# A change to a kernel

A Trainium2 kernel in raw Bass. Each change is traced through the code before it is run; then its result is given, and at the end why.

## The inputs

From the reference program:

~~~python
D_MODEL = 1024
BATCH = 1
SEQ = 1024
DEPTH = 2
DEC_BATCH = 8
DEC_SEQ = 8
PAST_LEN = 2048
PAGE_SIZE = 128
N_A = DEPTH // 2
N_B = DEPTH - N_A
D_RNN = D_MODEL
N_LRU_BLOCKS = 4
LRU_BW = D_RNN // N_LRU_BLOCKS
CONV_W = 4
C_GATE = 8.0
N_HEADS = 16
N_KV_HEADS = 4
HEAD_DIM = 64
GROUP = N_HEADS // N_KV_HEADS
WINDOW = 128
ATTN_BLOCK = WINDOW
N_BUCKETS = 32
MAX_DISTANCE = 128
D_FF = 3 * D_MODEL
FFN_CONV_W = 3
EPS = 1e-6
NEG_INF = -1e30
kernel_name = "yoco_rglru_swa_sink_convffn_step"
~~~

The reference program's inputs, by name, type and shape:

~~~text
x_prompt: float32 [1, 1024, 1024]
x_sample: float32 [8, 8, 1024]
state_lru_h: float32 [1, 8, 1024]
state_lru_conv: float32 [1, 8, 3, 1024]
state_ffn_conv: float32 [2, 8, 2, 3072]
cache_k_win: float32 [8, 128, 4, 64]
cache_v_win: float32 [8, 128, 4, 64]
a_norm: float32 [1, 1024]
a_w_in: float32 [1, 1024, 2048]
a_conv_w: float32 [1, 4, 1024]
a_conv_b: float32 [1, 1024]
a_gate_r_w: float32 [1, 4, 256, 256]
a_gate_r_b: float32 [1, 1024]
a_gate_i_w: float32 [1, 4, 256, 256]
a_gate_i_b: float32 [1, 1024]
a_lambda: float32 [1, 1024]
a_w_out: float32 [1, 1024, 1024]
kv_norm: float32 [1024]
w_kv: float32 [1024, 512]
b_kv: float32 [512]
k_norm: float32 [64]
b_norm: float32 [1, 1024]
w_q: float32 [1, 1024, 1024]
b_q: float32 [1, 1024]
q_norm: float32 [1, 64]
sinks: float32 [1, 16]
w_o: float32 [1, 1024, 1024]
b_o: float32 [1, 1024]
rel_bias: float32 [32, 16]
f_norm: float32 [2, 1024]
f_w_up: float32 [2, 1024, 6144]
f_conv_w: float32 [2, 3, 3072]
f_conv_b: float32 [2, 3072]
f_w_down: float32 [2, 3072, 1024]
~~~

## The kernel

This version passes the check below. Parts that the changes do not touch are left out, as marked.

~~~python
from contextlib import ExitStack
import numpy as np
import concourse.bass as bass
from concourse import mybir
P = 128
F32 = mybir.dt.float32
F32R = mybir.dt.float32r
ACT = mybir.ActivationFunctionType
ALU = mybir.AluOpType
AX_X = mybir.AxisListType.X
ds = bass.ds
D = 1024
SEQ = 1024
DEC_B = 8
DEC_T = 8
NS = DEC_B * DEC_T
T = SEQ + NS
KD = D // P
LRU_BLOCKS = 4
CONV_W = 4
# ... lines 21 to 25 left out
HD = 64
WIN = 128
# ... lines 28 to 38 left out
N_A = 0
N_OUT = N_A + 4 * LRU_BLOCKS
N_F0 = N_OUT + KD // 2
N_KV = N_F0 + NFB * (FB + KD // 2)
N_Q = N_KV + 2
N_O = N_Q + KD // 2
N_F1 = N_O + KD // 2
N_END = N_F1 + NFB * (FB + KD // 2)
(C_ANORM, C_CONVW, C_CONVB, C_RB, C_IB, C_LAM, C_KVN, C_BN, C_FN, C_BO, C_BQ, C_BKV, C_SCONV, C_SH) = \
# ... lines 48 to 51 left out
KB = WIN + 1
# ... lines 53 to 59 left out
        self.eng, self.sem, self.at = eng, sem, 0
    def mark(self, ins):
        ins.then_inc(self.sem, 1)
        self.at = self.at + 1
    def settle(self):
        self.eng.wait_ge(self.sem, self.at)
def wait(eng, sem, value):
    if not isinstance(value, int) or value > 0:
        eng.wait_ge(sem, value)
def build(nc, A):
    with ExitStack() as ctx:
        def sem(name):
            return ctx.enter_context(nc.semaphore(name))
        base = (nc.sbuf_base + 63) // 64 * 64
        top = [base]
        def at(name, shape, dt, offset):
            return nc.alloc_sbuf_tensor_at(name, shape, dt, offset=offset)
        def take(name, shape, dt):
            offset = top[0]
            top[0] += (int(np.prod(shape[1:])) * 4 + 31) // 32 * 32
            return at(name, shape, dt, offset)
# ... lines 81 to 83 left out
        reg_c = top[0]
        sc4 = take("sc4", [P, 4, T], F32R)
        reg_b = top[0]
        sb = take("sb", [P, 2 * FB, T], F32R)
        reg_end = top[0]
        raw = [take(f"raw{s}", [P, KD * P], F32) for s in range(2)]
        whi = [take(f"whi{s}", [P, KD * P], F32R) for s in range(2)]
        wlo = [take(f"wlo{s}", [P, KD * P], F32R) for s in range(2)]
        convin = take("convin", [P, 1120], F32)
        y = take("y", [P, T], F32)
        rstd = take("rstd", [P, T], F32)
# ... lines 95 to 98 left out
        fcol = take("fcol", [P, FT, NFROW], F32)
        fstash = take("fstash", [P, FT, 2 + 2 * DEC_B], F32)
        ident = take("ident", [P, P], F32)
        ones = take("ones", [P, P], F32)
        blockones = take("blockones", [P, P], F32)
        epst = take("epst", [P, 1], F32)
# ... lines 105 to 111 stand in the diff
        assert top[0] <= nc.sbuf_usable_end, top[0]
        def split_of(big):
            return ([big[:, k, :] for k in range(FB)] + [sc4[:, k, :] for k in range(2)],
                    [big[:, FB + k, :] for k in range(FB)] + [sc4[:, 2 + k, :] for k in range(2)])
        split_a, split_b = split_of(sa), split_of(sb)
# ... lines 117 to 122 stand in the diff
        qz = at("qz", [P, KD, T], F32, reg_a)
# ... lines 124 to 130 stand in the diff
        vp = at("vp", [P, NB - 1, 256], F32, top[0])
        ck = take("ck", [P, DEC_B, 256], F32)
        kct = take("kct", [P, 2, DEC_B * WIN], F32)
        cv = take("cv", [P, DEC_B, 256], F32)
        vnew = take("vnew", [DEC_T, DEC_B, 256], F32)
        pb = [take("pb0", [P, 4, 2 * WIN], F32), take("pb1", [P, 4, 2 * WIN], F32),
# ... lines 137 to 145 left out
        raw_ready = [sem(f"raw_ready{s}") for s in range(2)]
        hi_ready = [sem(f"hi_ready{s}") for s in range(2)]
        lo_ready = [sem(f"lo_ready{s}") for s in range(2)]
        bank_ready = [sem(f"bank_ready{b}") for b in range(6)]
        bank_free = [sem(f"bank_free{b}") for b in range(6)]
        rows_in = [sem(f"rows_in{i}") for i in range(9)]
# ... lines 152 to 170 left out
        kv_biased = sem("kv_biased")
        sp_exp = sem("sp_exp")
        sp_ready = sem("sp_ready")
        hist_ready = sem("hist_ready")
# ... lines 175 to 184 stand in the diff
        root_ready = sem("root_ready")
        scan_done = sem("scan_done")
        hlast_done = sem("hlast_done")
        z_ready = sem("z_ready")
        z_hi = sem("z_hi")
        z_lo = sem("z_lo")
        z_lo_pool = sem("z_lo_pool")
# ... lines 192 to 236 left out
        def chunk(c):
            return ds(CHUNKS[c][0], CHUNKS[c][1])
        def bank(b, c):
            return ps[:, b, 0:CHUNKS[c][1]]
        def sp_view(buf, hist):
            w = SEQ + hist
            return buf[:, 0:w], buf[:, w:w + DEC_B * (DEC_T + hist)].rearrange("p (b t) -> p b t", b=DEC_B)
        def gate_tiles(c, m):
# ... lines 245 to 252 stand in the diff
            return ap.rearrange("p (b t) -> p b t", b=DEC_B)
        def w_cols(w, col):
            return w.rearrange("(k p) n -> p k n", p=P)[:, :, ds(col, P)]
# ... lines 256 to 260 left out
        SET_BANK = [0, 1, 2, 3, 4, 5] + [0, 1, 2, 3, 4, 5] + [0, 1] + [2, 1, 4, 5, 2, 1] + [6, 7]
# ... lines 262 to 266 left out
        def lo_base(u):
            return 0 if u == 0 else 3 * KD + 3 * KD // 2 * (u - 1)
        def lo_base_pool(u):
# ... lines 270 to 275 stand in the diff
                return y[:, ds((i % 2) * 384, w)]
            return convin[:, ds(8 + (i % 2) * 384, w)]
        def root_buffer(i):
            return rstd if i >= 3 and i % 2 == 1 else convin
# ... lines 280 to 365 left out
        def _(eng):
            def token_rows(tt):
                if tt < 8:
                    src, dst = A["x_prompt"][0, tt * P:(tt + 1) * P, :], xrows[:, tt, :]
                else:
                    src, dst = A["x_sample"].rearrange("b t d -> (b t) d"), xrows[0:NS, 8, :]
                eng.dma_start(dst, src).then_inc(rows_in[tt], 16)
            def parameter_rows():
# ... lines 374 to 377 left out
                count = 0
# ... lines 379 to 382 left out
                for e in range(2):
                    for a in range(2):
                        dst = prow[14:15, a * 512:a * 512 + 512].rearrange("o (j e d) -> o j e d", j=4, e=2)[:, :, e, :]
                        eng.dma_start(dst, bq[:, a, e, :, :]).then_inc(prm_in, 16)
# ... lines 387 to 391 left out
                assert count == N_PRM, count
            def load(n, s, src, cols):
                if not isinstance(n, int):
                    n = eng.snap(eng.to_reg(n))
                    eng.wait_ge(rows_in[0], 16)
                wait(eng, lo_ready[s], n)
                eng.dma_start(raw[s][:, 0:cols].rearrange("p (k n) -> p k n", n=P), src).then_inc(raw_ready[s], 16)
# ... lines 399 to 415 stand in the diff
            conv_loads(0)
            for tt in range(6, 9):
                token_rows(tt)
            count = 0
            for layer in range(2):
                o = 20 * layer
                for r, src in ((0, A["f_conv_w"][layer]), (3, A["f_conv_b"][layer:layer + 1, :]),
# ... lines 423 to 434 left out
            with nc.allow_non_contiguous_dma(reason="a few single elements"):
                eng.dma_start(sinkb[:, :], bass.AP(A["sinks"].tensor, 0, [[0, P], [1, HEADS]])).then_inc(sink_in, 16)
# ... lines 437 to 532 left out
        def _(pe):
            pe.wait_ge(const_ready, 4)
            def set_up(first, end):
                for m in range(first, end):
# ... lines 537 to 552 left out
                    else:
                        _, tt, h = job
                        w = P if tt < 8 else NS
                        pe.wait_ge(rows_in[tt], 16)
                        for i in range(4):
                            k = 4 * h + i
# ... lines 559 to 572 stand in the diff
                last.then_inc(bank_ready[3 * s + c], 1)
            def unit(n, s, nk, m, before=None, stats_of=None):
                pe.wait_ge(hi_ready[s], n + 1)
                pe.wait_ge(lo_ready[s], n + 1)
                def stats_between(c, k):
                    if (c, k) == (1, nk - 2):
                        stats(stats_of, 0)
                for c in range(3):
                    piece(n, s, c, nk, m, before if stats_of is None else stats_between)
            def split_done(p, v=None):
                def before(c, k):
# ... lines 584 to 627 left out
            def normed(u):
                def before(c, k):
# ... lines 630 to 640 left out
            xc_split = ([xchi[:, k, :] for k in range(2)], [xclo[:, k, :] for k in range(2)])
            def lru_block(c, first=False):
                if first:
                    first_pair(0, split_a, 0, 0)
# ... lines 645 to 656 stand in the diff
            def z_split(base_count):
                def before(c, k):
# ... lines 659 to 676 stand in the diff
                            pe.matmul(out, whi[s][:, w], zlo, start=False, stop=False)
                            last = pe.matmul(out, wlo[s][:, w], zhi, start=False, stop=(k == KD - 1))
                        if ks[0] > 0:
                            last.then_inc(bank_ready[3 * s + c], 1)
            with pe.Fori(1, KD // 2 - 1) as i:
                for s in range(2):
                    unit(N_OUT + i, s, KD, split_a)
# ... lines 684 to 854 left out
            def values(p):
# ... lines 856 to 861 left out
                if b < NB:
                    for h in range(0 if b > 0 else 1, 2):
                        for e in range(2):
                            h0, col = HD * e, ds((2 * a + e) * HD, HD)
# ... lines 866 to 868 left out
                else:
                    pe.wait_ge(cache_gap, 2)
                    pe.wait_ge(vnew_in, 16 * DEC_B)
                    for r in range(DEC_B):
                        c0 = 32 * r
                        for new in range(2):
                            for e in range(2):
                                h0, col, pt = HD * e, ds((2 * a + e) * HD, HD), pt_buffer(2 * p + e)
# ... lines 877 to 884 left out
            for p in range(NPAIR):
                transposes(2 * p)
                if p >= 1:
                    values(p - 1)
                if p + 2 < NPAIR:
                    scores(p + 2)
# ... lines 891 to 897 stand in the diff
                    unit(N_O + i, s, KD, split_b)
            for s in range(2):
                unit(N_F1 - 1, s, KD, split_b, stats_of=3 if s == 1 else None)
            ffn(1, N_F1, split_a, sb, 2, 3)
# ... lines 902 to 904 left out
            for b in range(6):
                pe.wait_ge(bank_free[b], N_END)
# ... lines 907 to 916 left out
        def _(act):
            def set_up(first, end):
                for m in range(first, end, 2):
                    act.wait_ge(tr_ready, m + 1)
                    view, dst = job_out(setup[m], SET_BANK[m])
                    act.activation(dst, view, ACT.Copy).then_inc(tr_act, 1)
            def prep(n, s, cols, phase=""):
# ... lines 924 to 929 stand in the diff
            def square(v, k, c):
                act.wait_ge(sq_added, sq_base(v) + 3 * k + c - 2)
                act.activation(t1[:, chunk(c)], x[:, k, chunk(c)], ACT.Square).then_inc(sq_done, 1)
            def root(v, c):
                act.wait_ge(stat_ready, 3 * v + c + 1)
                act.activation(rstd[:, chunk(c)], bank(6 + c % 2, c), ACT.Sqrt, bias=epst[:, 0:1])\
                   .then_inc(stat_sqrt, 1)
            def norm_hi(u, v, chunks, m, between=None):
                for c in chunks:
                    for k in range(KD):
                        act.wait_ge(xn_mult, 24 * u + 8 * c + k + 1)
                        act.activation(m[0][k][:, chunk(c)], norm_buffer(u, 8 * c + k), ACT.Copy).then_inc(xn_hi, 1)
# ... lines 942 to 975 left out
            act.activation(spt[:, 1, :], spt[:, 0, :], ACT.Exp, scale=-1.0).then_inc(sp_exp, 1)
            def evac_conv(s, n, hist, convs, stashes):
                gp, gs = sp_view(convin, hist)
                wait(act, conv_done, convs)
                wait(act, stash_done, stashes)
                for c in range(3):
                    act.wait_ge(bank_ready[3 * s + c], n + 1)
                    lo, w = CHUNKS[c]
                    b = 3 * s + c
                    if c == 2:
                        act.activation(gs[:, :, hist:], requests(ps[:, b, SEQ - lo:w]), ACT.Copy)
                        w = SEQ - lo
                    act.activation(gp[:, hist + lo:hist + lo + w], ps[:, b, 0:w], ACT.Copy).then_inc(bank_free[b], 1)
            def lru_block(c, last):
# ... lines 990 to 1002 stand in the diff
                        apart()
# ... lines 1004 to 1037 stand in the diff
            lru_block(LRU_BLOCKS - 1, True)
            for k in range(KD - 2, KD):
                act.wait_ge(z_ready, k + 1)
                act.activation(split_a[0][k], z[:, k, :], ACT.Copy).then_inc(z_hi, 1)
            def squared(n, i, v, s, c):
                act.wait_ge(bank_free[3 * s + c], n + 1)
# ... lines 1044 to 1047 left out
            def residual(n, i, v, gain, big, last_cols, phase):
                for s in range(2):
                    for c in range(3):
                        squared(n, i, v, s, c)
                    kt = 2 * i + s
# ... lines 1053 to 1055 left out
            def last_residual(n, v, gain, m, last_cols, phase):
                i = KD // 2 - 1
                def highs(c):
                    for k in range(KD - 2, KD):
                        act.activation(m[0][k][:, chunk(c)], x[:, k, chunk(c)], ACT.Copy, scale=pcol[:, k, gain:gain + 1])\
                           .then_inc(xs_hi, 1)
# ... lines 1062 to 1245 left out
            for m in range(len(ends)):
                if m % 2 == 0:
                    act.wait_ge(tr_ready, NSET + m + 1)
                    view, dst = end_out(m)
                    act.activation(dst, view, ACT.Copy).then_inc(tr_act, 1)
            act.wait_ge(states_out, 16 * 8)
        @block.vector
        def _(dve):
# ... lines 1254 to 1260 left out
            def set_up(first, end):
                for m in range(first + 1, end, 2):
                    dve.wait_ge(tr_ready, m + 1)
                    view, dst = job_out(setup[m], SET_BANK[m])
                    dve.tensor_copy(dst, view).then_inc(tr_dve, 1)
            def prep(n, s, cols):
# ... lines 1267 to 1272 stand in the diff
            def norm(u, gain, v, chunks, m, between=None):
                if len(chunks) > 1:
                    for c in chunks:
# ... lines 1276 to 1303 left out
            def squares_in(c):
# ... lines 1305 to 1309 left out
                for k in range(SQ_ACT[c], KD):
                    seq.mark(dve.tensor_tensor(part if k > SQ_ACT[c] else total, x[:, k, chunk(c)], x[:, k, chunk(c)], ALU.mult))
                    seq.settle()
                    if k > SQ_ACT[c]:
                        ins = dve.tensor_tensor(total, total, part, ALU.add)
# ... lines 1315 to 1371 left out
            def conv(taps, hist, w, b, hists, free_banks, n, before):
                gp, gs = sp_view(convin, hist)
                before()
                for bk in free_banks:
                    dve.wait_ge(bank_free[bk], n + 1)
                dve.wait_ge(hist_ready, hists)
                yp, ys = y[:, 0:SEQ], requests(y[:, SEQ:T])
                for i in range(taps):
                    t = taps - 1 - i
                    for o, g, m in ((yp, gp[:, t:t + SEQ], "p"), (ys, gs[:, :, t:t + DEC_T], "s")):
                        if i == 0:
                            ins = dve.tensor_scalar(o, g, w(t), b, ALU.mult, ALU.add)
                        else:
                            ins = dve.scalar_tensor_tensor(o, g, w(t), o, ALU.mult, ALU.add)
                        if i < taps - 1:
                            seq.mark(ins)
                        else:
                            ins.then_inc(conv_done, 1)
                    if i < taps - 1:
                        seq.settle()
            def lru_block(c, last, start):
                seq.at = start
                for s in range(2):
# ... lines 1395 to 1440 stand in the diff
            lru_block(LRU_BLOCKS - 1, True, start + (LRU_BLOCKS - 1) * per)
# ... lines 1442 to 1449 stand in the diff
                dve.wait_ge(bank_ready[b], n + 1)
                xt = x[:, ds(2 * i + s, 1), chunk(c)].rearrange("p o t -> p (o t)")
                if bias_col is None:
                    ins = dve.tensor_tensor(xt, bank(b, c), xt, ALU.add)
                else:
                    ins = dve.scalar_tensor_tensor(xt, bank(b, c), pcol[:, ds(2 * i + s, 1), bias_col], xt,
                                                   ALU.add, ALU.add)
                ins.then_inc(bank_free[b], 1)
            def residual(n, i, next_cols, bias_col=None, last=False, low=None):
                for s in range(2):
# ... lines 1460 to 1463 left out
                    if low:
                        p, gain, big = low
                        kt = 2 * i + s
                        dve.wait_ge(bank_free[3 * s + 2], n + 1)
                        dve.wait_ge(xs_hi, xs_tiles(p) + kt + 1)
# ... lines 1469 to 1471 left out
            def last_residual(n, v, p, gain, m, next_cols, bias_col=None):
                i = KD // 2 - 1
                def lows(c):
                    for k in range(KD - 2, KD):
                        dve.wait_ge(xs_hi, xs_tiles(p) + FB + 2 * c + k - (KD - 2) + 1)
                        dve.wait_ge(bank_free[3 + c], n + 1)
                        dve.scalar_tensor_tensor(m[1][k][:, chunk(c)], x[:, k, chunk(c)], pcol[:, k, gain:gain + 1],
                                                 m[0][k][:, chunk(c)].bitcast(F32), ALU.mult, ALU.subtract)\
                           .then_inc(xs_lo, 1)
# ... lines 1481 to 1672 left out
            def take_out(p):
# ... lines 1674 to 1676 left out
                if b < NB:
                    dst = qz[:, 4 * a:4 * a + 4, b * WIN:(b + 1) * WIN]
                    dve.tensor_copy(dst, src.rearrange("p (j q) -> p j q", j=4)).then_inc(o_copied, 1)
                else:
                    dst = qz[:, 4 * a:4 * a + 4, SEQ:T].rearrange("p j (r t) -> p j r t", r=DEC_B)
                    dve.tensor_copy(dst, src[:, 0:32 * DEC_B].rearrange("p (r j t) -> p j r t", r=DEC_B, j=4))\
                       .then_inc(o_copied, 1)
            def request_queries(a):
                src = qz[:, 4 * a:4 * a + 4, SEQ:T].rearrange("p j (r t) -> p r j t", r=DEC_B)
                dst = convin[:, 256 * a:256 * a + 256].rearrange("p (r j t) -> p r j t", r=DEC_B, j=4)
# ... lines 1687 to 1694 left out
            def last_query_tile(i):
                t = 2 + KD - 1
                if i == 1:
                    seq.settle()
                    dve.scalar_tensor_tensor(qz[:, KD - 1, :], qz[:, KD - 1, :], qkn[:, 0:1], root_buffer(t)[:, 0:T],
                                             ALU.mult, ALU.mult).then_inc(hnorm, 1)
# ... lines 1701 to 1703 left out
            for n in range(NSTEP + 3):
# ... lines 1705 to 1709 left out
                    after_exp(n - 1)
                if n < 5:
                    last_query_tile(n)
                if 3 <= n < NSTEP + 3:
# ... lines 1714 to 1720 stand in the diff
            last_residual(N_F1 - 1, 3, 2, C_FN + 1, split_a, KD * P, bias_col=C_BO)
            ffn(1, N_F1)
            for m in range(len(ends)):
                if m % 2 == 1:
                    dve.wait_ge(tr_ready, NSET + m + 1)
                    view, dst = end_out(m)
                    dve.tensor_copy(dst, view).then_inc(tr_dve, 1)
        @block.gpsimd
        def _(pool):
# ... lines 1730 to 1734 left out
            def add(v, k, c):
                pool.wait_ge(sq_done, sq_base(v) + 3 * k + c + 1)
                pool.wait_ge(sq_added, sq_base(v) + 3 * k + c - 2)
                pool.tensor_tensor(t2[:, chunk(c)], t2[:, chunk(c)], t1[:, chunk(c)], ALU.add).then_inc(sq_added, 1)
# ... lines 1739 to 1758 left out
            for i, (c, k) in enumerate((c, k) for c in range(3) for k in range(SQ_ACT[c])):
# ... lines 1760 to 1763 left out
                else:
                    pool.wait_ge(sq_added, i)
                    pool.tensor_tensor(t2[:, chunk(c)], t2[:, chunk(c)], t, ALU.add).then_inc(sq_added, 1)
            pool.wait_ge(tr_act, n_set_act)
            pool.wait_ge(tr_dve, n_set_dve)
            def history(hist, src, convs, stashes):
                _, gs = sp_view(convin, hist)
                wait(pool, conv_done, convs)
                wait(pool, stash_done, stashes)
                pool.tensor_copy(gs[:, :, 0:hist], src.rearrange("p o (b w) -> p (o b) w", b=DEC_B))\
                    .then_inc(hist_ready, 1)
            def new_state(hist, dst_p, dst_s, b, n):
                gp, gs = sp_view(convin, hist)
                pool.wait_ge(bank_free[b], n + 1)
                pool.tensor_copy(dst_p, gp[:, SEQ:SEQ + hist].rearrange("p (o w) -> p o w", o=1))
                pool.tensor_copy(dst_s.rearrange("p o (b w) -> p (o b) w", b=DEC_B), gs[:, :, DEC_T:])\
                    .then_inc(stash_done, 1)
            def lru_block(c, last):
                for s in range(2):
                    kt = 2 * c + s
                    history(3, pcol[:, ds(kt, 1), C_SCONV:C_SCONV + 24], 2 * kt, kt)
# ... lines 1785 to 1799 stand in the diff
                    pool.tensor_copy(lstash[:, ds(kt, 1), 24:32].rearrange("p o b -> p (o b)"),
                                     requests(h[:, SEQ:T])[:, :, DEC_T - 1]).then_inc(hlast_done, 1)
            lru_block(0, False)
# ... lines 1803 to 1805 left out
            def ffn(layer):
                base = layer * FT
                with pool.Fori(0, FT) as f:
# ... lines 1809 to 1812 left out
                    pool.wait_ge(conv_done, 2 * (KD + g) + 2)
                    pool.tensor_copy(fstash[:, ds(f, 1), 0:2], gp[:, SEQ:SEQ + 2].rearrange("p (o w) -> p o w", o=1))
                    pool.tensor_copy(fstash[:, ds(f, 1), 2:18].rearrange("p o (b w) -> p (o b) w", b=DEC_B),
                                     gs[:, :, DEC_T:]).then_inc(stash_done, 1)
            pool.wait_ge(z_ready, KD)
            pool.wait_ge(hlast_done, KD)
# ... lines 1819 to 1827 left out
            for i in range(NSTEP):
# ... lines 1829 to 1831 left out
                if b < NB:
                    w = pb[i % NPB][:, :, (0 if b > 0 else WIN):]
                else:
# ... lines 1835 to 1841 stand in the diff
            pool.wait_ge(fst_cp, STATE0[1])
            ffn(1)
def onehot_strip():
# ... lines 1845 to 1860 left out
def kernel(**inputs):
# ... lines 1862 to 1866 left out
    arrays, A = {}, {}
    for name, a in [*inputs.items(), ("onehot", onehot_strip())]:
        a = _np.ascontiguousarray(a)
        arrays[f"in_{name}"] = a
        A[name] = nc.dram_tensor(f"in_{name}", a.shape, _mybir.dt.from_np(a.dtype), kind="ExternalInput").ap()
    for name, shape in _OUTS:
        A[name] = nc.dram_tensor(f"out_{name}", shape, _mybir.dt.float32, kind="ExternalOutput").ap()
# ... lines 1874 to 1876 left out
~~~

## The check

Each version is built for the chip and then run in the instruction-level simulator with its race detector on. The run must end, and the outputs must be finite and agree with the reference within bounds. A version can fail by a data race, a semaphore race, a deadlock, NaN or inf, wrong values, a read of memory that it has not written, or a refusal by the build. The simulator fills memory that was never written with NaN and refuses most reads of bytes that still belong to an earlier tile.

## Change 1, to the kernel above

~~~diff
--- before.py
+++ after.py
@@ -105,7 +105,7 @@
         qkn = take("qkn", [P, 2], F32)
         sp = take("sp", [P, 2, KD], F32)
         spt = take("spt", [P, 4, KD], F32)
-        h0a = take("h0a", [P, DEC_B], F32)
+        h0a = take("h0a", [P, 2, DEC_B], F32)
         sinkb = take("sinkb", [P, HEADS], F32)
         sinks_s = take("sinks_s", [P, KV_HEADS], F32)
         stat = take("stat", [P, 3, 4 * NPB], F32)
@@ -117,6 +117,7 @@
         z = at("z", [P, KD, T], F32, reg_b)
         xchi = at("xchi", [P, 2, T], F32R, reg_b + KD * T * 4)
         xclo = at("xclo", [P, 2, T], F32R, reg_b + (KD + 2) * T * 4)
+        xcf = at("xcf", [P, 4, T], F32, reg_b + KD * T * 4)
         xrows = at("xrows", [P, 9, D], F32, reg_b)
         prow = xrows[NS:NS + NPROW, 8, :]
         frow = at("frow", [NFROW, D_FF], F32, reg_b + 9 * D * 4)
@@ -124,7 +125,6 @@
         kf = at("kf", [P, 2, KT], F32, reg_a + KD * T * 4)
         reg_v = reg_a + KD * T * 4 + 2 * KT * 4
         vt = at("vt", [P, NB, 256], F32, reg_v)
-        tlast = at("tlast", [P, 2, T], F32, reg_c + 2 * T * 4)
         top[0] = reg_c
         bias = take("bias", [P, HEADS, 2 * WIN], F32)
         sbias = take("sbias", [P, KV_HEADS, LS], F32)
@@ -175,10 +175,12 @@
         conv_done = sem("conv_done")
         stash_done = sem("stash_done")
         gelu_done = sem("gelu_done")
+        branch_done = sem("branch_done")
         hhi_done = sem("hhi_done")
         hlo_done = sem("hlo_done")
         xc_hi = sem("xc_hi")
         xc_lo = sem("xc_lo")
+        xc_again = sem("xc_again")
         tanh_done = sem("tanh_done")
         a_ready = sem("a_ready")
         one_a2 = sem("one_a2")
@@ -245,8 +247,12 @@
             if m == 0:
                 return t1[:, :], t2[:, :]
             if isinstance(c, int) and c == LRU_BLOCKS - 1:
-                return tlast[:, 0, :], tlast[:, 1, :]
+                return convin[:, 8:8 + T], rstd[:, :]
             return tuple(z[:, ds(2 * c + 2 + i, 1), :].rearrange("p o t -> p (o t)") for i in range(2))
+        def block_input(m):
+            return (xcf[:, 0, :], y[:, :])[m]
+        def root_scratch(m):
+            return xcf[:, 2 + m, :]
         def blocks(ap):
             return ap.rearrange("p (b c) -> p b c", c=KB)
         def requests(ap):
@@ -270,6 +276,14 @@
             return 3 * KD // 2 * (u - 1)
         def xs_tiles(p):
             return 12 * p
+        Z_DVE = 3
+        Z_LO_PARTS = 2 * Z_DVE
+        Z_HI = 3 * (KD - 2) + 2
+        Z_LO = Z_LO_PARTS + 2
+        def z_split_by(c, k):
+            if c < 2 and k < Z_DVE:
+                return z_lo, Z_DVE * c + k + 1
+            return z_lo_pool, (KD - 2 - Z_DVE) * c + k + 1 - (Z_DVE if c < 2 else 0)
         def norm_buffer(u, i):
             w = CHUNKS[i // KD][1]
             if u == 0 or i % 4 < 2:
@@ -399,17 +413,24 @@
             w_in, w_out = A["a_w_in"][0], A["a_w_out"][0]
             def gate_w(w, c, m):
                 return w[0][ds(c, 1), :, m * P:(m + 1) * P].rearrange("a (k p) n -> p (a k) n", p=P)
+            def gate_load(n, s, w, c):
+                if not isinstance(n, int):
+                    n = eng.snap(eng.to_reg(n))
+                    eng.wait_ge(rows_in[0], 16)
+                wait(eng, lo_ready[s], n)
+                for m in range(2):
+                    dst = raw[s][:, 2 * P * m:2 * P * (m + 1)].rearrange("p (k n) -> p k n", n=P)
+                    eng.dma_start(dst, gate_w(w, c, m)).then_inc(raw_ready[s], 16)
             def conv_loads(c):
                 for s in range(2):
                     load(4 * c, s, w_cols(w_in, D + c * 256 + s * P), KD * P)
             def lru_loads(c):
                 if not isinstance(c, int):
                     conv_loads(c)
-                for s in range(2):
-                    load(4 * c + 1, s, w_cols(w_in, c * 256 + s * P), KD * P)
-                for m in range(2):
-                    load(4 * c + 2 + m, 0, gate_w(A["a_gate_r_w"], c, m), 2 * P)
-                    load(4 * c + 2 + m, 1, gate_w(A["a_gate_i_w"], c, m), 2 * P)
+                load(4 * c + 1, 0, w_cols(w_in, c * 256), KD * P)
+                gate_load(4 * c + 1, 1, A["a_gate_r_w"], c)
+                gate_load(4 * c + 2, 0, A["a_gate_i_w"], c)
+                load(4 * c + 3, 1, w_cols(w_in, c * 256 + P), KD * P)
             for tt in range(6):
                 token_rows(tt)
             parameter_rows()
@@ -559,14 +580,14 @@
                             last = pe.transpose(ps[:, bk, i * w:(i + 1) * w], xrows[0:w, tt, k * P:(k + 1) * P],
                                                 ident[0:w, 0:w])
                     last.then_inc(tr_ready, 1)
-            def piece(n, s, c, nk, m, before=None):
+            def piece(n, s, c, nk, m, before=None, k0=0):
                 wait(pe, bank_free[3 * s + c], n)
                 out = bank(3 * s + c, c)
                 mhi, mlo = m
                 for k in range(nk):
                     if before:
                         before(c, k)
-                    w = ds(k * P, P)
+                    w = ds((k0 + k) * P, P)
                     pe.matmul(out, whi[s][:, w], mhi[k][:, chunk(c)], start=(k == 0), stop=False)
                     pe.matmul(out, whi[s][:, w], mlo[k][:, chunk(c)], start=False, stop=False)
                     last = pe.matmul(out, wlo[s][:, w], mhi[k][:, chunk(c)], start=False, stop=(k == nk - 1))
@@ -645,12 +666,16 @@
                 else:
                     for s in range(2):
                         unit(4 * c, s, KD, split_a)
-                for s in range(2):
-                    unit(4 * c + 1, s, KD, split_a)
+                unit(4 * c + 1, 0, KD, split_a)
                 pe.wait_ge(xc_lo, 2 * c + 2)
-                for m in range(2):
-                    for s in range(2):
-                        unit(4 * c + 2 + m, s, 2, xc_split)
+                for s in (1, 0):
+                    n = 4 * c + 2 - s
+                    pe.wait_ge(hi_ready[s], n + 2)
+                    pe.wait_ge(lo_ready[s], n + 2)
+                    for m in range(2):
+                        for ch in range(3):
+                            piece(n + m, s, ch, 2, xc_split, k0=2 * m)
+                unit(4 * c + 3, 1, KD, split_a)
             lru_block(0, first=True)
             with pe.Fori(1, LRU_BLOCKS) as c:
                 lru_block(c)
@@ -659,18 +684,19 @@
                     pe.wait_ge(z_lo, base_count + k + 1)
                 return before
             for ks in (range(KD - 2), range(KD - 2, KD)):
-                for s in range(2):
-                    if ks[0] == 0:
-                        pe.wait_ge(hi_ready[s], N_OUT + 1)
-                        pe.wait_ge(lo_ready[s], N_OUT + 1)
-                    for c in range(3):
+                for c in range(3):
+                    for s in range(2):
                         if ks[0] == 0:
+                            if c == 0:
+                                pe.wait_ge(hi_ready[s], N_OUT + 1)
+                                pe.wait_ge(lo_ready[s], N_OUT + 1)
                             pe.wait_ge(bank_free[3 * s + c], N_OUT)
                         for k in ks:
                             if k < KD - 2:
-                                pe.wait_ge(z_lo_pool, k + 1)
+                                done, count = z_split_by(c, k)
+                                pe.wait_ge(done, count)
                             else:
-                                pe.wait_ge(z_lo, k - (KD - 2) + 1)
+                                pe.wait_ge(z_lo, Z_LO_PARTS + k - (KD - 2) + 1)
                             w, out = ds(k * P, P), bank(3 * s + c, c)
                             zhi, zlo = split_a[0][k][:, chunk(c)], split_a[1][k][:, chunk(c)]
                             pe.matmul(out, whi[s][:, w], zhi, start=(k == 0), stop=False)
@@ -891,7 +917,7 @@
                 transposes(2 * p + 1)
             values(NPAIR - 1)
             pe.wait_ge(o_copied, NPAIR)
-            unit(N_O, 0, KD, split_b, z_split(2))
+            unit(N_O, 0, KD, split_b, z_split(Z_LO))
             unit(N_O, 1, KD, split_b)
             with pe.Fori(1, KD // 2 - 1) as i:
                 for s in range(2):
@@ -924,6 +950,10 @@
                 act.wait_ge(raw_ready[s], raw_count_at(n, phase))
                 wait(act, bank_ready[3 * s + 2], n)
                 act.activation(whi[s][:, 0:cols], raw[s][:, 0:cols], ACT.Copy).then_inc(hi_ready[s], 1)
+            def prep_gates(n, s):
+                act.wait_ge(raw_ready[s], 16 * (n + 2))
+                act.wait_ge(bank_ready[3 * s + 2], n)
+                act.activation(whi[s][:, 0:4 * P], raw[s][:, 0:4 * P], ACT.Copy).then_inc(hi_ready[s], 2)
             act.wait_ge(const_ready, 4)
             def apart():
                 act.wait_ge(const_ready, 4)
@@ -990,13 +1020,13 @@
                 for s in range(2):
                     n, kt = 4 * c, 2 * c + s
                     evac_conv(s, n, 3, 2 * kt, kt)
-                    prep(n + 1, s, KD * P)
+                    if s == 0:
+                        prep(n + 1, 0, KD * P)
+                    else:
+                        prep_gates(n + 1, 1)
                     act.wait_ge(conv_done, 2 * kt + 2)
                     act.activation(xchi[:, s, :], y[:, :], ACT.Copy).then_inc(xc_hi, 1)
-                wait(act, hlast_done, 2 * c)
-                wait(act, z_ready, 2 * c)
-                for s in range(2):
-                    n = 4 * c + 1
+                def branch(s, n, prepare):
                     for ch in range(3):
                         b = 3 * s + ch
                         act.wait_ge(bank_ready[b], n + 1)
@@ -1004,34 +1034,66 @@
                         act.activation(z[:, ds(2 * c + s, 1), chunk(ch)], bank(b, ch).rearrange("p (o t) -> p o t", o=1),
                                        ACT.Gelu_apprx_tanh).then_inc(bank_free[b], 1)
                         if ch == 1:
-                            prep(n + 1, s, 2 * P)
+                            prepare()
+                wait(act, hlast_done, 2 * c)
+                wait(act, z_ready, 2 * c)
+                branch(0, 4 * c + 1, lambda: prep_gates(4 * c + 2, 0))
                 if last:
-                    act.wait_ge(bank_ready[5], 4 * c + 2)
-                    for k in range(KD - 2):
-                        act.wait_ge(z_ready, k + 1)
-                        act.activation(split_a[0][k], z[:, k, :], ACT.Copy).then_inc(z_hi, 1)
-                for m in range(2):
-                    n, kt = 4 * c + 2 + m, 2 * c + m
-                    for s, t, col in zip(range(2), gate_tiles(c, m), (C_RB, C_IB)):
+                    act.wait_ge(stash_done, KD)
+                    act.wait_ge(conv_done, 2 * KD)
+                for s, col in ((1, C_RB), (0, C_IB)):
+                    for m in range(2):
+                        n, kt = 4 * c + 2 - s + m, 2 * c + m
+                        t = gate_tiles(c, m)[1 - s]
                         for ch in range(3):
                             b = 3 * s + ch
                             apart()
                             act.wait_ge(bank_ready[b], n + 1)
                             act.activation(t[:, chunk(ch)], bank(b, ch), ACT.Sigmoid,
                                            bias=pcol[:, ds(kt, 1), col]).then_inc(bank_free[b], 1)
-                            if ch == 1:
-                                prep(n + 1, s, 2 * P if m == 0 else KD * P)
+                            if m == 1 and ch == 1:
+                                prep(n + 1, s, KD * P)
+                act.wait_ge(bank_free[5], 4 * c + 3)
+                act.wait_ge(bank_free[2], 4 * c + 4)
+                apart()
+                act.wait_ge(xc_again, c + 1)
                 for m in range(2):
-                    n, kt = 4 * c + 2 + m, 2 * c + m
-                    t = gate_tiles(c, m)[0]
-                    act.wait_ge(bank_free[2], n + 1)
-                    apart()
-                    act.activation(rstd[:, :], t, ACT.Tanh, scale=sp[:, 0, ds(kt, 1)]).then_inc(tanh_done, 1)
+                    kt = 2 * c + m
+                    act.activation(root_scratch(m), gate_tiles(c, m)[0], ACT.Tanh, scale=sp[:, 0, ds(kt, 1)])\
+                       .then_inc(tanh_done, 1)
+                for m in range(2):
+                    kt, t = 2 * c + m, gate_tiles(c, m)[0]
                     apart()
                     act.wait_ge(tanh_done, kt + 1)
                     act.activation(t, t, ACT.Exp, scale=sp[:, 1, ds(kt, 1)]).then_inc(a_ready, 1)
-                    act.wait_ge(one_a2, kt + 1)
-                    act.activation(y[:, :], y[:, :], ACT.Sqrt).then_inc(root_ready, 1)
+                def roots(m):
+                    act.wait_ge(one_a2, 2 * c + m + 1)
+                    act.activation(block_input(m), block_input(m), ACT.Sqrt).then_inc(root_ready, 1)
+                if not last:
+                    roots(0)
+                    roots(1)
+                    branch(1, 4 * c + 3, lambda: prep(4 * c + 4, 1, KD * P))
+                    return
+                def highs(ch, ks):
+                    for k in ks:
+                        act.wait_ge(z_ready, k + 1)
+                        act.activation(split_a[0][k][:, chunk(ch)], z[:, k, chunk(ch)], ACT.Copy).then_inc(z_hi, 1)
+                def taken(ch):
+                    act.wait_ge(bank_ready[3 + ch], 4 * c + 4)
+                    act.activation(z[:, KD - 1, chunk(ch)], bank(3 + ch, ch), ACT.Copy).then_inc(bank_free[3 + ch], 1)
+                taken(0)
+                highs(0, range(KD - 2))
+                prep(4 * c + 4, 1, KD * P)
+                roots(0)
+                taken(1)
+                highs(1, range(Z_DVE))
+                roots(1)
+                highs(1, range(Z_DVE, KD - 2))
+                taken(2)
+                highs(2, range(KD - 2))
+                for ch in range(3):
+                    act.wait_ge(bank_free[3 + ch], 4 * c + 4)
+                act.activation(z[:, KD - 1, :], z[:, KD - 1, :], ACT.Gelu_apprx_tanh).then_inc(branch_done, 1)
             lru_block(0, False)
             with act.Fori(1, LRU_BLOCKS - 1) as c:
                 lru_block(c, False)
@@ -1267,6 +1329,10 @@
                 dve.wait_ge(hi_ready[s], n + 1)
                 dve.tensor_tensor(wlo[s][:, 0:cols], raw[s][:, 0:cols], whi[s][:, 0:cols].bitcast(F32), ALU.subtract)\
                    .then_inc(lo_ready[s], 1)
+            def prep_gates(n, s):
+                dve.wait_ge(hi_ready[s], n + 2)
+                dve.tensor_tensor(wlo[s][:, 0:4 * P], raw[s][:, 0:4 * P], whi[s][:, 0:4 * P].bitcast(F32), ALU.subtract)\
+                   .then_inc(lo_ready[s], 2)
             def recip(v, c):
                 dve.wait_ge(stat_sqrt, 3 * v + c + 1)
                 seq.mark(dve.reciprocal(rstd[:, chunk(c)], rstd[:, chunk(c)]))
@@ -1395,46 +1461,75 @@
                     n, kt = 4 * c, 2 * c + s
                     wait(dve, xc_lo, kt)
                     conv(CONV_W, 3, lambda t: pcol[:, ds(kt, 1), C_CONVW + t], pcol[:, ds(kt, 1), C_CONVB], kt + 1,
-                         (3 * s, 3 * s + 1, 3 * s + 2), n, lambda: prep(n + 1, s, KD * P))
+                         (3 * s, 3 * s + 1, 3 * s + 2), n,
+                         lambda: prep(n + 1, 0, KD * P) if s == 0 else prep_gates(n + 1, 1))
                     dve.wait_ge(xc_hi, kt + 1)
                     dve.tensor_tensor(xclo[:, s, :], y[:, :], xchi[:, s, :].bitcast(F32), ALU.subtract)\
                        .then_inc(xc_lo, 1)
-                for s in range(2):
-                    prep(4 * c + 2, s, 2 * P)
-                for m in range(2):
-                    for s in range(2):
-                        prep(4 * c + 3 + m, s, 2 * P if m == 0 else KD * P)
-                for m in range(2):
-                    n, kt = 4 * c + 2 + m, 2 * c + m
-                    ta, tb = gate_tiles(c, m)
-                    dve.wait_ge(xc_lo, 2 * c + 2)
-                    seq.mark(dve.tensor_tensor(y[:, :], xchi[:, m, :].bitcast(F32), xclo[:, m, :].bitcast(F32), ALU.add))
+                prep_gates(4 * c + 2, 0)
+                prep(4 * c + 3, 1, KD * P)
+                def gated(m):
+                    dve.wait_ge(bank_free[2], 4 * c + 3 + m)
+                    tb = gate_tiles(c, m)[1]
+                    seq.mark(dve.tensor_tensor(tb, tb, block_input(m), ALU.mult))
+                def decay(m):
+                    kt, ta, yb = 2 * c + m, gate_tiles(c, m)[0], block_input(m)
+                    dve.wait_ge(a_ready, kt + 1)
+                    seq.mark(dve.tensor_tensor(yb, ta, ta, ALU.mult))
                     seq.settle()
-                    dve.wait_ge(bank_free[5], n + 1)
-                    seq.mark(dve.tensor_tensor(tb, tb, y[:, :], ALU.mult))
-                    seq.settle()
-                    dve.wait_ge(a_ready, kt + 1)
-                    seq.mark(dve.tensor_tensor(y[:, :], ta, ta, ALU.mult))
-                    seq.settle()
-                    dve.scalar_tensor_tensor(y[:, :], y[:, :], 1.0, rstd[:, :], ALU.add, ALU.mult).then_inc(one_a2, 1)
-                    first1, first2 = (requests(t[:, SEQ:T])[:, :, 0] for t in (ta, tb))
+                    dve.scalar_tensor_tensor(yb, yb, 1.0, root_scratch(m), ALU.add, ALU.mult).then_inc(one_a2, 1)
+                    first1 = requests(ta[:, SEQ:T])[:, :, 0]
                     h0 = pcol[:, ds(kt, 1), C_SH:C_SH + DEC_B].rearrange("p o b -> p (o b)")
-                    seq.mark(dve.tensor_tensor(h0a[:, :], first1, h0, ALU.mult))
+                    seq.mark(dve.tensor_tensor(h0a[:, m, :], first1, h0, ALU.mult))
                     seq.settle()
                     seq.mark(dve.tensor_scalar(first1, first1, 0.0, None, ALU.mult))
+                def scan(m):
+                    kt, (ta, tb) = 2 * c + m, gate_tiles(c, m)
+                    first2 = requests(tb[:, SEQ:T])[:, :, 0]
                     dve.wait_ge(root_ready, kt + 1)
-                    seq.mark(dve.tensor_tensor(tb, tb, y[:, :], ALU.mult))
+                    seq.mark(dve.tensor_tensor(tb, tb, block_input(m), ALU.mult))
                     seq.settle()
-                    seq.mark(dve.tensor_tensor(first2, first2, h0a[:, :], ALU.add))
+                    seq.mark(dve.tensor_tensor(first2, first2, h0a[:, m, :], ALU.add))
                     seq.settle()
                     dve.tensor_tensor_scan(tb, ta, tb, 0.0, ALU.mult, ALU.add).then_inc(scan_done, 1)
-                    if last:
-                        dve.wait_ge(scan_done, kt + 1)
-                        dve.wait_ge(z_ready, kt)
-                        zt = z[:, ds(kt, 1), :].rearrange("p o t -> p (o t)")
-                        dve.tensor_tensor(zt, zt, tb, ALU.mult).then_inc(z_ready, 1)
+                def lows(ch):
+                    for k in range(Z_DVE):
+                        dve.wait_ge(z_hi, (KD - 2) * ch + k + 1)
+                        dve.tensor_tensor(split_a[1][k][:, chunk(ch)], z[:, k, chunk(ch)],
+                                          split_a[0][k][:, chunk(ch)].bitcast(F32), ALU.subtract).then_inc(z_lo, 1)
+                dve.wait_ge(xc_lo, 2 * c + 2)
+                dve.wait_ge(bank_ready[2], 4 * c + 4)
+                dve.tensor_tensor(block_input(0), xchi[:, 0, :].bitcast(F32), xclo[:, 0, :].bitcast(F32), ALU.add).then_inc(xc_again, 1)
+                prep(4 * c + 4, 0, KD * P)
+                dve.wait_ge(xc_again, c + 1)
+                for m in range(2):
+                    gated(m)
+                seq.settle()
+                decay(0)
+                if last:
+                    lows(0)
+                decay(1)
+                if last:
+                    prep(4 * c + 4, 1, KD * P)
+                scan(0)
+                if last:
+                    lows(1)
+                scan(1)
+                if not last:
+                    prep(4 * c + 4, 1, KD * P)
+                    return
+                for m in range(2):
+                    kt = 2 * c + m
+                    dve.wait_ge(scan_done, kt + 1)
+                    dve.wait_ge(z_ready, kt)
+                    if m == 0:
+                        dve.wait_ge(bank_free[2], 4 * c + 2)
+                    else:
+                        dve.wait_ge(branch_done, 1)
+                    zt = z[:, ds(kt, 1), :].rearrange("p o t -> p (o t)")
+                    dve.tensor_tensor(zt, zt, gate_tiles(c, m)[1], ALU.mult).then_inc(z_ready, 1)
             start = seq.at
-            per = 2 * 2 * (CONV_W - 1) + 2 * 7
+            per = 2 * 2 * (CONV_W - 1) + 2 * 6
             lru_block(0, False, start)
             with dve.Fori(1, LRU_BLOCKS - 1) as c:
                 lru_block(c, False, start + c * per)
@@ -1442,8 +1537,7 @@
             assert seq.at == start + LRU_BLOCKS * per, (seq.at, start, per)
             for k in range(KD - 2, KD):
                 dve.wait_ge(z_ready, k + 1)
-                dve.wait_ge(z_hi, k + 1)
-                dve.wait_ge(hlast_done, KD)
+                dve.wait_ge(z_hi, 3 * (KD - 2) + k - (KD - 2) + 1)
                 dve.tensor_tensor(split_a[1][k], z[:, k, :], split_a[0][k].bitcast(F32), ALU.subtract).then_inc(z_lo, 1)
             def added(n, i, s, c, bias_col):
                 b = 3 * s + c
@@ -1714,7 +1808,7 @@
                     copies(n - 3)
             take_out(NPAIR - 1)
             for k in range(KD):
-                dve.wait_ge(z_hi, KD + k + 1)
+                dve.wait_ge(z_hi, Z_HI + k + 1)
                 dve.tensor_tensor(split_b[1][k], qz[:, k, :], split_b[0][k].bitcast(F32), ALU.subtract).then_inc(z_lo, 1)
             with dve.Fori(0, KD // 2 - 1) as i:
                 residual(N_O + i, i, KD * P, bias_col=C_BO, low=(2, C_FN + 1, sa))
@@ -1785,15 +1879,19 @@
                     pool.wait_ge(hist_ready, kt + 1)
                     new_state(3, lstash[:, ds(kt, 1), 32:35], lstash[:, ds(kt, 1), 0:24], 3 * s + 2, 4 * c)
                 if last:
-                    for k in range(KD - 2):
-                        pool.wait_ge(z_hi, k + 1)
-                        pool.tensor_tensor(split_a[1][k], z[:, k, :], split_a[0][k].bitcast(F32), ALU.subtract)\
-                            .then_inc(z_lo_pool, 1)
+                    for ch in range(3):
+                        for k in range(Z_DVE if ch < 2 else 0, KD - 2):
+                            pool.wait_ge(z_hi, (KD - 2) * ch + k + 1)
+                            pool.tensor_tensor(split_a[1][k][:, chunk(ch)], z[:, k, chunk(ch)],
+                                               split_a[0][k][:, chunk(ch)].bitcast(F32), ALU.subtract).then_inc(z_lo_pool, 1)
                 for m in range(2):
                     kt = 2 * c + m
                     h = gate_tiles(c, m)[1]
                     pool.wait_ge(scan_done, kt + 1)
                     if not last:
+                        if m == 1:
+                            for b in range(3, 6):
+                                pool.wait_ge(bank_free[b], 4 * c + 4)
                         zt = z[:, ds(kt, 1), :].rearrange("p o t -> p (o t)")
                         pool.tensor_tensor(zt, zt, h, ALU.mult).then_inc(z_ready, 1)
                     pool.tensor_copy(lstash[:, ds(kt, 1), 35:36], h[:, SEQ - 1:SEQ].rearrange("p (o t) -> p o t", o=1))
@@ -1835,7 +1933,7 @@
                     w = pb[i % NPB][:, :, :].rearrange("p a b -> p (a b)")[:, 0:2 * LS].rearrange("p (h s) -> p h s", h=2)
                 pool.wait_ge(inv_ready, i + 1)
                 pool.tensor_tensor(w, w, inv.broadcast_to([P, m, w.shape[2]]), ALU.mult).then_inc(p_ready, 1)
-            pool.wait_ge(z_hi, KD + 1)
+            pool.wait_ge(z_hi, Z_HI + 1)
             pool.wait_ge(o_copied, NPAIR)
             sum_squares(3)
             pool.memset(convin[:, 0:FFN_W - 1], 0.0)
~~~

### Trace

1. Hunks in order.
- h0a gains an m axis (+32 bytes).
- xcf aliases xchi (tiles 0,1) and xclo (tiles 2,3); tlast goes.
- New semaphores: branch_done, xc_again.
- gate_tiles for the last block, m=1, become convin[8:8+T] and rstd; block_input and root_scratch are added.
- Z_* constants and z_split_by.
- Queue: gate_load issues two DMAs per slot, and the block order changes.
- PE: piece gets k0; block order; the output projection goes chunk-outer; N_O base is Z_LO.
- ACT: prep_gates, branch, batched tanh/exp, highs/taken.
- DVE: prep_gates, gated/decay/scan/lows; per; z_hi counts.
- Pool: chunked lows, a bank_free wait before z, a new z_hi count.

2. Slot counts. Slot 0 of block c holds n=4c (conv), 4c+1 (branch 0), 4c+2 and 4c+3 (i gate). Slot 1 holds 4c, then 4c+1 and 4c+2 (r gate), then 4c+3 (branch 1). Each gate_load adds 32 to raw_ready; prep_gates waits `16 * (n + 2)`. At c=0, slot 1: conv gives 16, gates 48, and the wait is 48. Could an early part of either DMA satisfy it? 48 is the full total, and the previous load had landed, because the queue waits lo_ready[1] >= 1. Next, load(3,1) waits lo_ready >= 3, and conv 1 plus the increment of 2 makes 3. The block ends at 4 on both slots, as before. For c=3 the end is 16, and prep(16, s) waits on the same totals.

3. Is an increment of 2 on hi_ready and lo_ready legal? The Trainium skill, in its overview, gives compute semaphores as incrementing by 1; whether that bars 2 from an engine instruction it does not settle. No waiter needs the intermediate value: PE waits n+2, and the queue waits 4c+3 or 4c+4. This remains a small open risk.

4. Weight reuse. ACT prep_gates(4c+1,1) waits bank_ready[5] >= 4c+1, the conv's last piece. prep(4c+3,1), in the sigmoid loop at s=1, m=1, ch=1, waits bank_ready[5] >= 4c+3. PE reaches that after bank_free[5] >= 4c+2, given by the m=0 sigmoid already issued, so no cycle. prep(4c+4,0) waits bank_ready[2] >= 4c+4, which needs bank_free[2] >= 4c+3 from m=0, again earlier. wlo writes follow hi_ready. Gate columns: m occupies raw columns 256m to 256m+255, and piece uses `(k0 + k) * P` with k0=2m; these match. `start=(k == 0)` stays local to each bank's group.

5. Does each gate get its own bias and tile? s=1 carries a_gate_r_w, C_RB and gate_tiles[0]; s=0 carries a_gate_i_w, C_IB and gate_tiles[1]. Correct.

6. Aliases. DVE overwrites xchi[0] with the F32 sum after `dve.wait_ge(bank_ready[2], 4 * c + 4)`. The s=0, m=1, ch=2 piece is the last gate matmul, and the TensorE page says matmuls complete in program order, so s=1 reads are over too. ACT writes tanh over xclo only after xc_again >= c+1, when DVE has read xclo[0]. y still holds the second tile's conv output: nothing writes y between conv(s=1) and decay(1), so gated(1) multiplies the right value. Its write is covered through conv_done, ACT's copy and xc_hi.

7. gated waits bank_free[2] >= 4c+3+m: conv 4c+1, branch 4c+2, gates 4c+3 and 4c+4. Right. decay overwrites yb after seq.settle and a_ready; exp(0) follows tanh(0) and exp(1) follows tanh_done 2c+2. The zeroing of first1 is marked; is it settled before tensor_tensor_scan reads ta? scan(m) marks the tb product and settles, covering it. h0a has one row per m, so decay(1) before scan(0) does not clobber.

8. seq count: conv 2*2*3=12; gated 2, decay 6, scan 4, so 12 more. `per = 2 * 2 * (CONV_W - 1) + 2 * 6` = 24; the assertion holds.

9. Next block's writes. ACT writes xchi[0] for c+1 after that block's conv_done, which DVE issues after scan(0)'s read was settled. z[2c+1] held block c-1's h tile; branch(1) follows `wait(act, hlast_done, 2 * c)`. Pool multiplies z[2c+1] only after bank_free[3..5] >= 4c+4, which branch(1) gives.

10. Last block, c=3. convin as ta: 8+1088=1096 fits 1120; stash_done 8 and conv_done 16 cover the Pool and DVE uses. rstd as tb: tanh no longer goes there, and norm reads finished before the convs. Highs overwrite split_a[0] chunk ch after taken(ch) saw bank_ready[3+ch] >= 16; the branch matmul for that chunk was the last reader of those columns.

11. Last-block order. ACT: taken(0), highs(0), prep(16,1), roots(0), taken(1), highs(1,0..2), roots(1), the rest. DVE: decay(0), lows(0), decay(1), prep(16,1), scan(0), lows(1), scan(1). lows(0) needs z_hi 1..3: reached before ACT waits on DVE. roots(0) needs decay(0), which precedes lows(0). prep(16,1) on DVE needs ACT's hi, issued before roots(0). lows(1) needs z_hi 7..9, ahead of roots(1). ACT's prep waits bank_ready[5] >= 16; PE needs bank_free[5] >= 15 from the sigmoid. No cycle. Pool waits z_hi up to 18 before its state copies, but neither ACT nor DVE waits on hlast there.

12. z counts. z_hi: 18, then 19 and 20; DVE waits 19, 20; Z_HI=20. z_lo: 6, then 7, 8; Z_LO=8. z_lo_pool: chunk 0 1..3, chunk 1 4..6, chunk 2 7..12; z_split_by gives (0,3)=1, (1,3)=4, (2,0)=7. z_ready: Pool reaches 6, DVE waits 6 then 7, so the increments are ordered. z[7] gets the raw copy, then gelu after all three bank_free >= 16, and DVE waits branch_done.

13. Removed `dve.wait_ge(hlast_done, KD)`: it guarded tlast, which lay over sc4 tiles 2,3, now free. The new reader is Pool's copy from rstd. The next rstd writer shown is root(1,c), after stat_ready, which needs Pool's sums, issued after `pool.wait_ge(hlast_done, KD)`. Part of that Pool text (1819 to 1827) is left out; the printed wait stands before it.

14. Chunk-outer projection: each of the six banks keeps its own group, opened at k=0 and stopped at k=7, and whi[s] is free at bank_ready[3s+2]. The residual adds wait per bank, so a changed arrival order does no harm.

15. Weighing: no fault followed to a failure. The riskiest new access is the write over xchi[0] and xclo, closed by the bank_ready[2] wait and xc_again. Left over are the increment of 2 and unseen lines. The forecast is a pass.

Verdict before the run: it passes the check (chance of passing: 80 in 100).

### Result

The version passed the check. It also gave the right result on a Trainium2 chip.

## Why change 1 passed

A near version read memory that it had not written, or went out of bounds:

~~~text
RuntimeError: Attempt to read data for sbuf tensor xcf_81 (id: 38) accessed memory that's potentially conflicting with
  - xchi_79 (line 76, 
~~~

From that version to this one:

~~~diff
--- before.py
+++ after.py
@@ -1500,5 +1500,5 @@
                 dve.wait_ge(xc_lo, 2 * c + 2)
                 dve.wait_ge(bank_ready[2], 4 * c + 4)
-                dve.tensor_tensor(xcf[:, 0, :], xcf[:, 0, :], xcf[:, 2, :], ALU.add).then_inc(xc_again, 1)
+                dve.tensor_tensor(block_input(0), xchi[:, 0, :].bitcast(F32), xclo[:, 0, :].bitcast(F32), ALU.add).then_inc(xc_again, 1)
                 prep(4 * c + 4, 0, KD * P)
                 dve.wait_ge(xc_again, c + 1)
~~~

The easiest break is where `xcf` is laid over `xchi` and `xclo`. `xcf[:, 0, :]` is the memory of `xchi[:, 0, :]`, and `xcf[:, 2, :]` that of `xclo[:, 0, :]`, both last written under the old names. The kernel reads them with `xchi[:, 0, :].bitcast(F32)` and `xclo[:, 0, :].bitcast(F32)` and writes the sum through `block_input(0)`, so `gated(0)` later reads `xcf` bytes written as `xcf`. `root_scratch(m)` is likewise written by the tanh before `decay(m)` reads it.

The near version read both operands as `xcf`. Its message names a read of `xcf_81` conflicting with `xchi_79`, which fits the operand `xcf[:, 0, :]`. The rule comes from the message and the check's terms: most reads of bytes still owned by one tensor through an overlapping one are refused. The arithmetic and addresses were otherwise the same, so that refusal likely concerns the checker only; its effect on a chip was not run.

Order is held separately. `dve.wait_ge(bank_ready[2], 4 * c + 4)` places the overwrite after the last gate matmul, because matmuls complete in program order, as the TensorE page states. `act.wait_ge(xc_again, c + 1)` keeps the tanh off `xclo` until the sum has read it.

The trace in hindsight. The forecast was right. Step 6 decided it: it closed the overwrite of `xchi` and the tanh over `xclo` by order. It never asked under which name the bytes are read, which is where the near version failed, so that risk was closed only in part. Step 2 is loose, not false, in "`prep(16, s)` waits on the same totals": the block ends at 16 as before, ACT's `prep` waits `bank_ready[3 * s + 2]` for 16, and the 17 that the DVE `prep` waits for on `hi_ready[s]` includes ACT's own increment for n = 16. ACT's `raw_count_at` is not printed. The other counts recount correctly: 24 increments per block, `Z_HI` 20, `Z_LO` 8 and 12 Pool parts. The result settles step 3's doubt about `then_inc(hi_ready[s], 2)`: it was accepted, and the chip gave the right result. Step 13 rested partly on left-out Pool lines.

To carry over. When a change adds a tensor over memory that other tensors own, check for each read that the bytes were last written under the name being read, and separately that every earlier reader is finished before the new name's first write.
